# A change to a kernel

A Trainium2 kernel in Tile. Each change is traced through the code before it is run; then its result is given, and at the end why.

## The inputs

From the reference program:

~~~python
D_MODEL = 1024
BATCH = 1
SEQ = 1024
DEPTH = 2
N_MIXERS = 4
CONV_WIDTH = 3
CONV_DIM = D_MODEL
DIL_WINDOWS = (128, 512, 2048)
DIL_RATES = (1, 4, 16)
DIL_HEADS = 8
DIL_HEAD_DIM = D_MODEL // DIL_HEADS
DIL_DIM = DIL_HEADS * DIL_HEAD_DIM
SWA_HALF = 128
SWA_Q_HEADS = 16
SWA_KV_HEADS = 4
SWA_HEAD_DIM = 64
SWA_DIM = SWA_Q_HEADS * SWA_HEAD_DIM
DIFF_HEADS = 8
DIFF_HEAD_DIM = D_MODEL // (2 * DIFF_HEADS)
DIFF_DIM = DIFF_HEADS * 2 * DIFF_HEAD_DIM
Q_BLOCK = 128
ROPE_THETA = 10000.0
NORM_EPS = 1e-6
SUBLN_EPS = 1e-5
NEG_INF = -1e30
DEPTH_2 = 1
N_MIXERS_2 = 2
N_A_LAYERS = (DEPTH_2 + N_MIXERS_2 - 1) // N_MIXERS_2
N_B_LAYERS = DEPTH_2 // N_MIXERS_2
A_HEADS = D_MODEL // 128
A_HEAD_DIM = 128
A_V_DIM = 128
Q_RANK = 256
KV_RANK = 256
IDX_HEADS = 8
IDX_DIM = 64
TOPK_MAX = 256
A_IN = Q_RANK + KV_RANK + IDX_DIM + IDX_HEADS
NUM_BUCKETS = 32
MAX_DISTANCE = 128
G_HEADS = 4
G_KD = D_MODEL // 2
G_VD = D_MODEL
G_DK = G_KD // G_HEADS
G_DV = G_VD // G_HEADS
def setup_inputs(seed=0):
    out = dict(first_inputs(seed))
    for name, value in second_inputs(seed + 1).items():
        if name != "x":
            out[name + "_2"] = value
    return out
def setup_inputs(seed=0):
    import zlib
    import numpy as np
    out = dict(_drawn_inputs(seed))
    spreads = {}
    factors = {'norm_g': 4.194,
     'rel_bias_2': 4.321,
     'a_g_cq_2': 4.285,
     'a_g_ckv_2': 3.426,
     'g_mix_2': 3.22,
     'f_conv_b_2': 6.746}
    for name, (base, spread) in spreads.items():
        noise = np.random.default_rng([zlib.crc32(name.encode()), seed]).standard_normal(out[name].shape)
        drawn = base * np.exp(spread * noise) if base else spread * noise
        out[name] = __import__('jax').numpy.asarray(drawn.astype(out[name].dtype))
    for name, factor in factors.items():
        out[name] = (out[name] * factor).astype(out[name].dtype)
    return out
~~~

## The kernel

This version passes the check below. Parts that the changes do not touch are left out, as marked.

~~~python
import math
from contextlib import nullcontext
from itertools import chain
import numpy as np
S = 1024
D = 1024
EPS = 1e-6
NEG = -1e30
DFF = 2816
NF = DFF // 128
HEADS = 8
def _blocks(w):
    k, n = w.shape
    return np.ascontiguousarray(w.reshape(k // 128, 128, n // 128, 128).transpose(2, 1, 0, 3))
def _cols(v):
    return np.ascontiguousarray(v.reshape(-1, 128).T)
COLS = {}
def _host(inp):
    f = lambda n: np.asarray(inp[n])
    ins = {}
    ins["xT"] = np.ascontiguousarray(f("x")[0].T).reshape(8, 128, S)
    ins["crow"] = np.ascontiguousarray(np.concatenate([f("c"), f("c_2")], 0))
    parts = {
        "cc": _cols(f("c")[0]),
        "b0": _cols(f("b_mod")[0]), "b1": _cols(f("b_mod")[1]), "b2": _cols(f("ada_b_2")[0]),
        "g0": _cols(f("norm_g")[0]), "g1": _cols(f("norm_g")[1]), "gf": _cols(f("final_g")),
        "gm": _cols(f("g_mix_2")[0]), "gn": _cols(f("g_ffn_2")[0]), "go": _cols(f("g_final_2")),
        "ck0": _cols(f("conv_k")[0, 0]), "ck1": _cols(f("conv_k")[0, 1]),
# ... lines 29 to 91 left out
class Arena:
    FRESH = 16
    SMALL = 2
    def __init__(self, pages, make):
        self.make = make
        self.words = pages
        self.pages = [[None, None, [(0, n, 0)]] for n in pages]
        self.clock = 0
        self.left = self.low = sum(pages)
    @staticmethod
    def runs(gaps, words):
        for i in range(len(gaps)):
            _, n, stamp = gaps[i]
            j = i
            while n < words and j + 1 < len(gaps) and gaps[j + 1][0] == gaps[i][0] + n:
                j += 1
                n += gaps[j][1]
                stamp = max(stamp, gaps[j][2])
            if n >= words:
                yield stamp, n - words, i, j
    def new(self, words, rounded=False):
        words = (words + 7) // 8 * 8
        best = None
        for at, (kind, _, gaps) in enumerate(self.pages):
            if (at < self.SMALL) != (words <= 288):
                continue
            big = self.words[at] > 1024 >= words
            empty = sum(g[1] for g in gaps) == self.words[at]
            if kind == rounded:
                for stamp, waste, i, j in self.runs(gaps, words):
                    key = (big, self.clock - stamp < self.FRESH and stamp > 0, stamp, waste)
                    if best is None or key < best[0]:
                        best = key, at, i, j
            elif empty and self.words[at] >= words:
                stamp = max(g[2] for g in gaps)
                key = (big, self.clock - stamp < self.FRESH and stamp > 0, stamp + self.FRESH,
                       0)
                if best is None or key < best[0]:
                    best = key, at, 0, len(gaps) - 1
        if best is None:
            raise MemoryError(f"{words} of {self.left} words left: "
                              f"{[(p[0], [g[:2] for g in p[2]]) for p in self.pages]}")
        _, page, i, j = best
        p = self.pages[page]
        gaps = p[2]
        if p[0] != rounded:
            p[0], p[1] = rounded, self.make(page, self.words[page])
        at = gaps[i][0]
        rest = gaps[j][0] + gaps[j][1] - at - words
        gaps[i:j + 1] = [(at + words, rest, gaps[j][2])] if rest else []
        self.left -= words
        self.low = min(self.low, self.left)
        return Buf(self, page, p[1], at, words)
    def free(self, buf):
        self.clock += 1
        self.left += buf.n
        gaps = self.pages[buf.page][2]
        gaps.append((buf.at, buf.n, self.clock))
        gaps.sort()
class Buf:
    def __init__(self, arena, page, tiles, at, n):
        self.arena, self.page, self.at, self.n = arena, page, at, n
        f, r, b = tiles
        self.f = f[:, at:at + n]
        self.r = r[:, at:at + n]
        self.b = b[:, 2 * at:2 * (at + n)]
    def free(self):
        self.arena.free(self)
def emit(tc, I, OUT):
# ... lines 161 to 165 left out
    BF = mybir.dt.bfloat16
    AF, OP, AX = mybir.ActivationFunctionType, mybir.AluOpType, mybir.AxisListType
    T, V, A, G = nc.tensor, nc.vector, nc.scalar, nc.gpsimd
    dma = nc.sync.dma_start
    PS, DR = bass.MemoryType.PSUM, bass.MemoryType.DRAM
    sp = tc.tile_pool(name="sb", bufs=1)
    pp = tc.tile_pool(name="ps", bufs=1, space=PS)
    dp = tc.tile_pool(name="dr", bufs=1, space=DR)
    with sp as sp, pp as pp, dp as dp:
        serial = [0]
        banks = {"mm": [0, 1, 2], "ps": [3, 4, 5], "po": [6, 7]}
        def psum(tag):
            serial[0] += 1
            ring = banks[tag]
            ring.append(ring.pop(0))
            return pp.tile([128, 512], F32, name=f"p{serial[0]}", tag=f"bank{ring[-1]}")
        def dram(shape, dtype=F32):
            serial[0] += 1
            return dp.tile(list(shape), dtype, name=f"d{serial[0]}")
        def views(t):
            return t, t.bitcast(F32R), t.bitcast(BF)
        NRING = 3
        wring = []
        for j in range(3):
            t = views(sp.tile([128, 1024 * NRING], F32, name=f"wring{j}"))
            wring.append([Buf(None, None, t, 1024 * i, 1024) for i in range(NRING)])
        words = (tile.free_sbuf_bytes_per_partition(tc) - 256) // 4 // 8 * 8
        pages = [1024] * 2 + [1152] * 5
        pages += [1024] * ((words - sum(pages)) // 1024)
        def page_tile(i, n):
            serial[0] += 1
            return views(sp.tile([128, n], F32, name=f"page{serial[0]}", tag=f"page{i}"))
        ar = Arena(pages, page_tile)
        lastn = {}
        def mm(out, l, r, start, stop):
            lastn["mm"] = T.matmul(out, lhsT=l, rhs=r, start=start, stop=stop)
            return lastn["mm"]
# ... lines 203 to 206 left out
        G.affine_select(ident, ident, pattern=[[1, 128]], compare_op=OP.is_equal, fill=0.0,
                        base=0, channel_multiplier=-1)
# ... lines 209 to 215 left out
        def load_sil(i):
            sil[i], row = ar.new(1024), ar.new(1024)
            dma(row.f[0:1], I["crow"][i:i + 1])
            for j in range(2):
                p = psum("ps")
                mm(p, ones[0:1], row.f[0:1, 512 * j:512 * j + 512], True, True)
                A.activation(sil[i].f[:, 512 * j:512 * j + 512], p, AF.Silu)
            row.free()
# ... lines 224 to 226 left out
        mods = ar.new(96).f
        scol = ar.new(32).f
        ends0 = {}
        def modblock(j, b, ring):
            w = ring[b % len(ring)]
            m = mods[:, 8 * j + b:8 * j + b + 1]
            at = COLS["b0"][0] + 8 * j + b
            if "x" in ends0:
                with tc.issue_after(ends0["x"].ins):
                    dma(w.f, I["wmod"][8 * j + b - 8])
            else:
                dma(w.f, I["wmod"][8 * j + b - 8])
            V.scalar_tensor_tensor(w.f, w.f, 1.0, sil[j // 6].f, op0=OP.mult, op1=OP.mult,
                                   accum_out=m)
            V.tensor_add(m, m, colt[:, at:at + 1])
        def shiftblock(b, ring):
            w = ring[b % len(ring)]
            wv = w.f.rearrange("p (k m) -> p k m", k=8)
            ends0["mod"] = dma(wv, I["wshift"][b])
            p = psum("ps")
            for k in range(8):
                mm(p[:, 0:1], wv[:, k], silc[:, k:k + 1], k == 0, k == 7)
            at = COLS["b0"][0] + b
            A.activation(mods[:, b:b + 1], p[:, 0:1], AF.Identity, bias=colt[:, at:at + 1])
        mring = []
        def modvec(j):
            for b in range(8):
                modblock(j, b, mring)
        def scale_col(i, gain, j):
            o = scol[:, 8 * i:8 * i + 8]
            V.scalar_tensor_tensor(o, mods[:, 8 * j:8 * j + 8], 1.0, gain, op0=OP.add,
                                   op1=OP.mult)
            return o
        wat = [0]
        def weight(src, k=8, m=128, lo_engine=None):
            i = wat[0] % NRING
            wat[0] += 1
            n = k * m
            raw, hi, lo = (wring[j][i] for j in range(3))
            v = lambda a: a[:, :n].rearrange("p (k m) -> p k m", k=k)
            dma(v(raw.f), src)
            A.activation(hi.r[:, :n], raw.f[:, :n], AF.Copy)
            (lo_engine or G).tensor_sub(lo.r[:, :n], raw.f[:, :n], hi.f[:, :n])
            return v(hi.r), v(lo.r)
        def split(hi, lo, src, hi_buf_f=None, engine=None):
            n = src.shape[-1]
            A.activation(hi.r[:, :n], src, AF.Copy)
            (engine or V).tensor_sub(lo.r[:, :n], src, hi.f[:, :n])
        def gemm(w, h, chunks, m=128, tag="mm"):
            whi, wlo = w
            out = {c: psum(tag) for c in chunks}
            kn = whi.shape[1]
            for c in chunks:
                for k in range(kn):
                    hi, lo = h[k][c]
                    mm(out[c][:m], whi[:, k], hi.r, k == 0, False)
                    mm(out[c][:m], whi[:, k], lo.r, False, False)
                    mm(out[c][:m], wlo[:, k], hi.r, False, k == kn - 1)
            return out
        def mm3(out, w, x, first, last):
            mm(out, w[0], x[0], first, False)
            mm(out, w[0], x[1], False, False)
            mm(out, w[1], x[0], False, last)
        def rr(pair):
            return pair[0].r, pair[1].r
        def new2(n=512):
            return ar.new(n, True), ar.new(n, True)
        def rstd_cols(ssum, dim, n=4):
            p = psum("ps")
            for t in range(n):
                mm(p[:, t:t + 1], ssum[:, 128 * t:128 * t + 128], ones[:, 0:1], True, True)
            b = ar.new(8)
            lastn[1] = V.tensor_scalar(b.f[:, 0:n], p[:, 0:n], 1.0 / dim, EPS, op0=OP.mult,
                                       op1=OP.add)
            G.tensor_tensor(b.f[:, 4:4 + n], b.f[:, 0:n], half[:, 0:n], op=OP.pow)
            return b
        def spread(cols, n=4):
            dg = ar.new(128 * n)
            V.tensor_tensor(dg.f.rearrange("p (t n) -> p t n", t=n),
                            ident.unsqueeze(1).to_broadcast([128, n, 128]),
                            cols.unsqueeze(2).to_broadcast([128, n, 128]), op=OP.mult)
            p = psum("ps")[:, :128 * n]
            lastn[2] = mm(p, ones, dg.f, True, True)
            dg.free()
            return p
        def square_sum(acc, x, k, engine=G, tl=slice(0, 512)):
            if k == 0:
                A.activation(acc.f[:, tl], x[:, tl], AF.Square)
                return
            sq = ar.new(512)
            A.activation(sq.f[:, tl], x[:, tl], AF.Square)
            (V if k == 7 else engine).tensor_add(acc.f[:, tl], acc.f[:, tl], sq.f[:, tl])
            sq.free()
        def norm_apply(x, y, bc, s, b, hi, lo, engine):
            pin = lows[-3] if len(lows) >= 3 else None
            with tc.issue_after(pin.ins) if pin else nullcontext():
                lastn[0] = V.scalar_tensor_tensor(y.f, x.f, s, bc, op0=OP.mult, op1=OP.mult)
            if engine is V:
                A.activation(hi.r, y.f, AF.Identity, bias=b)
                lows.append(V.scalar_tensor_tensor(lo.r, y.f, b, hi.f, op0=OP.add,
                                                   op1=OP.subtract))
            else:
                A.activation(y.f, y.f, AF.Identity, bias=b)
                split(hi, lo, y.f, engine=engine)
        lows = []
        def norm_stats(acc):
            r = rstd_cols(acc.f, D)
            acc.free()
            bc = spread(r.f[:, 4:8])
            r.free()
            return bc
        def norm_h(xs, acc, s, b, H, c, bc=None):
            bc = norm_stats(acc) if bc is None else bc
            for k in range(8):
                H[k][c] = new2()
                norm_apply(xs[k], xs[k], bc, s[:, k:k + 1], b[:, k:k + 1], *H[k][c],
                           G if k % 2 else V)
                xs[k].free()
        def free_h(H, c):
            for k in range(len(H)):
                for b in H[k][c]:
                    b.free()
                H[k][c] = None
        CH = lambda c: slice(512 * c, 512 * c + 512)
        def alternate(*gens):
            gens = [iter(g) for g in gens]
            while gens:
                for g in list(gens):
                    try:
                        next(g)
                    except StopIteration:
                        gens.remove(g)
        def drive(gen):
            while True:
                try:
                    next(gen)
                except StopIteration as e:
                    return e.value
        def take(gen, n):
            for _ in range(n):
                next(gen)
        class Steps:
            def __init__(self, gen):
                self.gen, self.done, self.value = gen, False, None
            def go(self, n=1):
                for _ in range(n):
                    if not self.done:
                        try:
                            next(self.gen)
                        except StopIteration as e:
                            self.done, self.value = True, e.value
            def finish(self):
                while not self.done:
                    self.go()
                return self.value
        LOOK = 2
        H = [[None, None] for _ in range(8)]
        s0 = scol[:, 0:8]
        Y = [[None, None] for _ in range(8)]
        ck = [col("ck0"), col("ck1"), col("ck2")]
        xbuf = [[ar.new(512) for _ in range(8)] for _ in range(2)]
        def load_x(c):
            xs, acc = [], ar.new(512)
            for k in range(8):
                x = xbuf[c][k]
                last = dma(x.f, I["xT"][k, :, CH(c)])
                square_sum(acc, x.f, k, engine=V)
                xs.append(x)
            if c:
                ends0["x"] = last
            return xs, acc
        own = []
        def weight0(i, j):
            raw, hi, lo = ar.new(1024), *new2(1024)
            dma(raw.f.rearrange("p (k m) -> p k m", k=8), I["w0i"][8 * i + j])
            A.activation(hi.r, raw.f, AF.Copy)
            V.tensor_sub(lo.r, raw.f, hi.f)
            raw.free()
            own.extend((hi, lo))
            return tuple(b.r.rearrange("p (k m) -> p k m", k=8) for b in (hi, lo))
        def conv_cx(j, chunks, t, ws=None, pc=None, px=None):
            wc, wx = ws or (weight(I["w0i"][8 + j]), weight(I["w0i"][16 + j]))
            pc = pc or gemm(wc, H, chunks)
            px = px or gemm(wx, H, chunks, tag="po")
            for c in chunks:
                cs = ar.new(512)
                A.activation(cs.f, pc[c], AF.Copy)
                V.tensor_mul(t.f[:, 1 + 512 * c:513 + 512 * c], cs.f, px[c])
                cs.free()
        def conv_zb(j, chunks, sz, ws=None, pz=None, pb=None):
            wz, wb = ws or (weight(I["w0i"][24 + j]), None)
            pz = pz or gemm(wz, H, chunks)
            for c in chunks:
                sz[c] = ar.new(512)
                A.activation(sz[c].f, pz[c], AF.Silu)
            pb = pb or gemm(wb or weight(I["w0i"][j]), H, chunks, tag="po")
            for c in chunks:
                V.tensor_mul(sz[c].f, sz[c].f, pb[c])
        def conv_out(j, t, sz):
            for c in range(2):
                u = ar.new(512)
                tv = lambda d: t.f[:, 512 * c + d:512 * c + d + 512]
                kc = lambda d: ck[d][:, j:j + 1]
                A.activation(u.f, tv(1), AF.Copy, scale=kc(1))
                V.scalar_tensor_tensor(u.f, tv(0), kc(0), u.f, op0=OP.mult, op1=OP.add)
                V.scalar_tensor_tensor(u.f, tv(2), kc(2), u.f, op0=OP.mult, op1=OP.add)
                V.tensor_mul(u.f, u.f, sz[c].f)
                Y[j][c] = new2()
                split(*Y[j][c], u.f, engine=G)
                u.free()
                sz[c].free()
            t.free()
        def new_t():
            t = ar.new(1026)
            V.memset(t.f[:, 0:1], 0.0)
            V.memset(t.f[:, 1025:1026], 0.0)
            return t, [None, None]
# ... lines 444 to 490 left out
        for b in own:
            b.free()
        mring.extend(ar.new(1024) for _ in range(3))
        conv_out(0, *ts[0])
        pending = [2, 3, 4, 5, 6, 7, 8, 9, 10, 11]
# ... lines 496 to 500 left out
            if j == 7:
                free_h(H, 0)
                free_h(H, 1)
            conv_out(j, t, sz)
            for _ in range(2 if j in (1, 3, 5) else 1):
                modvec(pending.pop(0))
        def weight_own(src, bufs):
            raw, hi, lo = ar.new(1024), *new2(1024)
            dma(raw.f.rearrange("p (k m) -> p k m", k=8), src)
            A.activation(hi.r, raw.f, AF.Copy)
            G.tensor_sub(lo.r, raw.f, hi.f)
            raw.free()
            bufs.extend((hi, lo))
            return tuple(b.r.rearrange("p (k m) -> p k m", k=8) for b in (hi, lo))
        def outproj(win, Y, c, gate, xold, xnew, each, apart=()):
            for k in range(8):
                mine = []
                w = weight_own(win[k], mine) if k in apart else weight(win[k])
                p = gemm(w, Y, (c,))[c]
                for b in mine:
                    b.free()
                lastn[3] = lastn["mm"]
                xo = ar.new(512)
                dma(xo.f, xold[k, :, CH(c)])
                V.scalar_tensor_tensor(xo.f, p, gate[:, k:k + 1], xo.f, op0=OP.mult, op1=OP.add)
                if xnew is not None:
                    dma(xnew[k, :, CH(c)], xo.f)
                each(k, xo)
                yield
        for b in mring + sil:
            b.free()
        X1 = dram([8, 128, S])
        s1 = scale_col(1, col("g1"), 4)
        wv = {}
        def value_weights(i):
            wv[i] = []
            for kk in range(4):
                raw, w = ar.new(1024), new2(1024)
                dma(raw.f.rearrange("p (k n) -> p k n", k=2), I["w1v"][i, kk])
                split(*w, raw.f, engine=V if kk % 2 else G)
                raw.free()
                wv[i].append(w)
        H = [[None, None] for _ in range(8)]
        for c in range(2):
            if c == 1:
                value_weights(0)
            xs, acc = [], ar.new(512)
            def each(k, x):
                square_sum(acc, x.f, k)
                xs.append(x)
            drive(outproj(I["w0o"], Y, c, mods[:, 16:24], I["xT"], X1, each))
            free_h(Y, c)
            norm_h(xs, acc, s1, mods[:, 24:32], H, c)
        scale = 128.0 ** -0.5
        rope = [ar.new(S) for _ in range(2)]
        mask1 = [ar.new(768) for _ in range(2)]
        for i in range(2):
# ... lines 558 to 560 left out
        m12 = [mask1[1].f[:, 384 * i:384 * i + 384] for i in range(2)]
        yscr = dram([8, 128, S])
        Yc = [[None, None] for _ in range(8)]
        def rotate(p, c, out):
            sw = ar.new(512)
            A.activation(sw.f[0:64], p[64:128], AF.Copy)
            A.activation(sw.f[64:128], p[0:64], AF.Copy)
            G.tensor_mul(sw.f, sw.f, rope[1].f[:, CH(c)])
# ... lines 569 to 581 left out
        def block(i):
            turn[0] += 1
            return gemm(weight(I["w1i"][i]), H, (0, 1), tag="po" if turn[0] % 2 == 0 else "mm")
        def attend(h, q, k, vs, sz):
# ... lines 586 to 590 left out
            for jj in range(4):
                p = psum("ps")
                for i in range(2):
                    J = 2 * jj + i
# ... lines 595 to 597 left out
                for i in range(2):
                    J = 2 * jj + i
# ... lines 600 to 605 left out
                for i in range(2):
                    J = 2 * jj + i
# ... lines 608 to 676 left out
            def turned(tiles):
                p = psum("ps")
                for i, tile_ in enumerate(tiles):
                    T.transpose(p[:, 128 * i:128 * i + 128], tile_, ident)
                pt = new2()
                A.activation(pt[0].r, p, AF.Copy)
                V.tensor_sub(pt[1].r, p, pt[0].f)
                return pt
# ... lines 685 to 701 left out
            def banded(i):
                s0 = lambda J, kk: S0[J // 2].f[:, 256 * (J % 2) + 128 * kk:
                                                256 * (J % 2) + 128 * kk + 128]
                pt = turned([s0((i - 1) % 8, 1), s0(i, 0), s0(i + 1, 1), s0(i + 2, 0)])
                p = psum("ps")
                for a in range(2):
                    tl = slice(256 * a, 256 * a + 256)
                    mm3(p[:, tl], v0(i + 2 * a), tuple(v[:, tl] for v in rr(pt)), True, True)
                for b in pt:
                    b.free()
                return p
# ... lines 713 to 757 left out
        for h in range(HEADS):
            q = [new2(S), new2(S), (ar.new(S),)]
            k = [new2(S + 128), new2(S), (ar.new(S),)]
            for b in k[0]:
                for at in (0, 64 + S):
                    G.tensor_copy(b.r[:, at:at + 64], blank)
            for g in range(3):
                for t, off, pad in ((q, 0, 0), (k, 24, 64)):
                    p = block(off + 8 * g + h)
                    for c in range(2):
                        if g == 0:
                            at = lambda v: v[:, pad + 512 * c:pad + 512 * c + 512]
                        else:
                            at = lambda v: v.rearrange("p (j n) -> p n j",
                                                       j=8)[:, 64 * c:64 * c + 64]
                        b = t[g]
                        rotate(p[c], c, (at(b[0].f),) if g == 2 else
                               (at(b[0].r), at(b[1].r), at(b[0].f)))
            vs = []
            for src in (vd[h, 0:S].rearrange("(t p) n -> p t n", p=128),
                        vd[h, 64:64 + S].rearrange("(p t) n -> p t n", t=8)):
                raw = ar.new(S)
                dma(raw.f.rearrange("p (t n) -> p t n", n=128), src)
                vs.append(new2(S))
                split(*vs[-1], raw.f, engine=V if len(vs) == 2 else G)
                raw.free()
            p = block(56 + h)
            if h == HEADS - 1:
                free_h(H, 0)
                free_h(H, 1)
            sz = ar.new(S)
            for c in range(2):
                A.activation(sz.f[:, CH(c)], p[c], AF.Tanh, scale=0.5)
                V.scalar_tensor_tensor(sz.f[:, CH(c)], sz.f[:, CH(c)], 1.0, p[c], op0=OP.add,
                                       op1=OP.mult)
            attend(h, q, k, vs, sz)
        for b in rope + mask1:
            b.free()
        banks["mm"].append(banks["ps"].pop(0))
        banks["mm"].append(banks["po"].pop(0))
        banks["mm"].append(banks["po"].pop(0))
        XF = dram([8, 128, S])
        fg2 = scol[:, 24:32]
        V.tensor_mul(fg2, col("gf"), col("gf"))
        s2 = scale_col(2, col("gm"), 7)
        V.tensor_mul(s2, s2, col("gf"))
        H2 = [[None, None] for _ in range(8)]
        def load_y(src, Y, c):
            for k in range(len(Y)):
                if Y[k][c] is not None:
                    continue
                y = ar.new(512)
                dma(y.f, src[k, :, CH(c)])
                Y[k][c] = new2()
                split(*Y[k][c], y.f, engine=G if k % 2 else V)
                y.free()
        def finish_layer1(c):
            xs, acc, acc2 = [], ar.new(512), ar.new(512)
            def each(k, x):
                sq = ar.new(512)
                A.activation(sq.f, x.f, AF.Square)
                fk = fg2[:, k:k + 1]
                if k == 0:
                    V.tensor_copy(acc.f, sq.f)
                    V.tensor_scalar(acc2.f, sq.f, fk, None, op0=OP.mult)
                else:
                    (V if k == 7 else G).tensor_add(acc.f, acc.f, sq.f)
                    V.scalar_tensor_tensor(acc2.f, sq.f, fk, acc2.f, op0=OP.mult, op1=OP.add)
                sq.free()
                xs.append(x)
            for _ in outproj(I["w1o"], Yc, c, mods[:, 40:48], X1, None, each,
                             () if c else (3,)):
                yield
            free_h(Yc, c)
            r1 = rstd_cols(acc.f, D)
            p = psum("ps")
            for t in range(4):
                mm(p[:, t:t + 1], acc2.f[:, 128 * t:128 * t + 128], ones[:, 0:1], True, True)
# ... lines 836 to 907 left out
        def project(c):
            xs = []
            def normed(which, gain):
                acc = ar.new(512)
                for i in range(2):
                    square_sum(acc, xs[which + i].f, i)
                r = rstd_cols(acc.f, 256)
                acc.free()
                bc = spread(r.f[:, 4:8])
                r.free()
                for i in range(2):
                    x = xs[which + i]
                    V.scalar_tensor_tensor(x.f, x.f, gain[:, i:i + 1], bc, op0=OP.mult,
                                           op1=OP.mult)
                    if which == 0:
                        cq[i][c] = new2()
                        split(*cq[i][c], x.f)
                        x.free()
                    else:
                        kv = new2()
                        split(*kv, x.f, engine=G)
                        x.free()
                        ckv[c] = (ckv[c] or []) + [kv]
            def block(b):
                p = gemm(weight(I["w2i"][b]), H2, (c,))[c]
                x = ar.new(512)
                A.activation(x.f, p, AF.Copy)
                xs.append(x)
            for b in range(2):
                block(b)
                yield
            normed(0, col("gq"))
            p = gemm(weight(I["w2k"], 8, 72), H2, (c,), 72)[c]
            kx = ar.new(512)
            A.activation(kx.f[0:72], p[:72], AF.Copy)
            for half_ in (0, 64):
                A.activation(kh.r[half_:half_ + 64, CH(c)], p[0:64], AF.Copy)
                V.tensor_sub(kl.r[half_:half_ + 64, CH(c)], p[0:64], kh.f[0:64, CH(c)])
            p = psum("ps")
# ... lines 947 to 950 left out
            pw = p[:, 0:288].rearrange("p (t n) -> p t n", n=72)[:, :, 64:72]
            wv = lambda b: b.f[:, 32 * c:32 * c + 32].rearrange("p (t n) -> p t n", n=8)
            A.activation(wv(wabs), pw, AF.Abs, scale=HEADS ** -0.5 * 64 ** -0.5)
            A.activation(wv(wsgn), pw, AF.Sign)
            yield
            for b in range(2, 4):
                block(b)
                yield
            free_h(H2, c)
            whi, wlo = weight(I["w2q"], 2, 512)
            for b in range(4):
                cs = slice(128 * b, 128 * b + 128)
                p = gemm((whi[:, :, cs], wlo[:, :, cs]), cq, (c,))[c]
                for i in range(2):
                    t = ar.new(512, True)
                    src = p[64 * i:64 * i + 64]
                    A.activation(t.r[0:64], src, AF.Copy)
                    V.tensor_sub(t.r[64:128], src, t.f[0:64])
                    qs[2 * b + i][c] = t
            yield
            normed(2, col("gkv"))
        def keys(c):
            def put(p, dst):
                x = ar.new(1024, True)
                A.activation(x.r[:, 0:512], p, AF.Copy)
                V.tensor_sub(x.r[:, 512:1024], p, x.f[:, 0:512])
                dma(*dst(x.f))
                x.free()
            for i in range(2):
                whi, wlo = weight(I["w2uk"][i])
                for h in range(4):
                    p = psum("mm")
                    for ct in range(2):
                        mm3(p, (whi[:, 2 * h + ct], wlo[:, 2 * h + ct]), rr(ckv[c][ct]),
                            ct == 0, ct == 1)
                    put(p, lambda v: (keysd[4 * i + h, :, :, CH(c)],
                                      v.rearrange("p (l n) -> p l n", l=2)))
                    yield
            for i in range(2):
                whi, wlo = weight(I["w2uv"][i], 2, 512)
                for t in range(4):
                    p = psum("mm")
                    for ct in range(2):
                        tok = tuple(v[:, 128 * t:128 * t + 128] for v in rr(ckv[c][ct]))
                        mm3(p, tok, (whi[:, ct], wlo[:, ct]), ct == 0, ct == 1)
                    put(p, lambda v: (
                        valsd[4 * i:4 * i + 4, :, :, 4 * c + t].rearrange("h p l n -> p l h n"),
                        v.rearrange("p (l h n) -> p l h n", l=2, h=4)))
                    yield
            for b in ckv[c]:
                for x in b:
# ... lines 1002 to 1034 left out
        def topk(scs, on_act=False):
# ... lines 1036 to 1041 left out
            def count(limit):
                for i, sc in enumerate(scs):
                    one = cnt[:, i:i + 1]
                    at = limit if isinstance(limit, float) else limit[:, i:i + 1]
                    if on_act:
                        A.activation(junk.b[:, 0:sc.n], sc.f, AF.Sign, scale=-1.0, bias=at,
                                     accum_out=one)
                    else:
                        V.tensor_scalar(junk.b[:, 0:sc.n], sc.f, at, None, op0=OP.is_ge,
                                        op1=OP.add, accum_out=one)
            def decide(value):
                if not on_act:
                    V.tensor_scalar(d, cnt, 256.0, value, op0=OP.is_lt, op1=OP.mult)
                    return
                for i, sc in enumerate(scs):
                    V.tensor_scalar(d[:, i:i + 1], cnt[:, i:i + 1], sc.n - 511.0, value,
                                    op0=OP.is_gt, op1=OP.mult)
# ... lines 1059 to 1072 left out
            for i, sc in enumerate(scs):
# ... lines 1074 to 1096 left out
                G.tensor_scalar(mask.b[:, :m], gt.f, -NEG, NEG, op0=OP.mult, op1=OP.add)
                masks.append(mask)
                for b in (gt, eq, cum, sc):
                    b.free()
# ... lines 1101 to 1103 left out
        SD = 128.0 ** -0.5
        pieces = {0: [(0, 256)], 1: [(0, 256)], 2: [(0, 384)], 3: [(0, 512)],
                  4: [(0, 384), (384, 256)], 5: [(0, 512), (512, 256)],
                  6: [(0, 512), (512, 384)], 7: [(0, 512), (512, 512)]}
        Y2 = [[None, None] for _ in range(HEADS)]
        yscr2 = dram([8, 128, S])
        ends = {}
        def head_query(c, h, state):
            n = 512 * (c + 1)
            raw, w = ar.new(296), new2(296)
            dma(raw.f[:, 0:256], I["w2uq"][h])
            split(*w, raw.f[:, 0:256], engine=G)
            raw.free()
            p = psum("ps" if h >= LOOK or c else "po")
            for i in range(2):
                mm3(p, tuple(v[:, 128 * i:128 * i + 128] for v in rr(w)), rr(cq[i][c]), i == 0,
                    i == 1)
            for b in w:
                b.free()
            q = new2()
            A.activation(q[0].r, p, AF.Copy, scale=SD)
            V.scalar_tensor_tensor(q[1].r, p, SD, q[0].f, op0=OP.mult, op1=OP.subtract)
            kb, vb = new2(n), new2(n)
            for i in range(2):
                G.dma_start(kb[i].r, keysd[h, :, i, 0:n].bitcast(F32R))
                G.dma_start(vb[i].r.rearrange("p (t n) -> p t n", n=128),
                            valsd[h, :, i, 0:n // 128].bitcast(F32R))
            state[h] = q, kb, vb
            yield
# ... lines 1133 to 1217 left out
        def attention(c, masks):
# ... lines 1219 to 1232 left out
            for i in range(2):
                for b in cq[i][c]:
                    b.free()
        X3 = dram([8, 128, S])
        H3 = [[None, None] for _ in range(8)]
        def finish_dsa(c, rest=()):
            load_y(yscr2, Y2, c)
            acc = ar.new(512)
            xs = []
            def each(k, x):
                square_sum(acc, x.f, k)
                xs.append(x)
            drive(outproj(I["w2o"], Y2, c, mods[:, 64:72], XF, X3, each))
            free_h(Y2, c)
            with tc.issue_after(lastn[3].ins):
                for _ in rest:
                    pass
            norm_h(xs, acc, s3, mods[:, 72:80], H3, c)
        s3 = scale_col(0, col("gn"), 10)
        fk = [col("fk0"), col("fk1"), col("fk2")]
        gscr = dram([NF, 128, S])
        edge = ar.new(2 * NF)
        def ffn_in(c, ubuf, g2):
            for f in range(NF):
                u, g = ubuf.f[:, 520 * (f % 2):520 * (f % 2) + 514], g2[f % 2]
                w = weight(I["w3i"][f])
                pin = ends.get((1, f - 14)) if c == 0 else None
                with tc.issue_after(pin.ins) if pin else nullcontext():
                    pu = gemm(w, H3, (c,))[c]
                ed = edge.f[:, 2 * f:2 * f + 2]
                if c == 0:
                    V.memset(u[:, 0:2], 0.0)
                else:
                    V.tensor_copy(u[:, 0:2], ed)
                A.activation(u[:, 2:514], pu, AF.Copy)
                if c == 0:
                    V.tensor_copy(ed, u[:, 512:514])
                pv = gemm(weight(I["w3i"][NF + f]), H3, (c,))[c]
                tv = lambda d: u[:, d:d + 512]
                kc = lambda d: fk[d][:, f:f + 1]
                V.tensor_scalar(g.f[:, :512], tv(2), kc(2), col("fb")[:, f:f + 1], op0=OP.mult,
                                op1=OP.add)
                V.scalar_tensor_tensor(g.f[:, :512], tv(1), kc(1), g.f[:, :512], op0=OP.mult,
                                       op1=OP.add)
                V.scalar_tensor_tensor(g.f[:, :512], tv(0), kc(0), g.f[:, :512], op0=OP.mult,
                                       op1=OP.add)
                A.activation(g.f[:, :512], g.f[:, :512], AF.Gelu)
                V.tensor_mul(g.f[:, :512], g.f[:, :512], pv)
                dma(gscr[f, :, CH(c)], g.f[:, :512])
            free_h(H3, c)
        Gt = [[None, None] for _ in range(NF)]
        def ffn_out(c):
            load_y(gscr, Gt, c)
            acc = ar.new(512)
            xs = []
            parts = [(0, 8), (8, 8), (16, 6)]
            def accumulate(p, w, a, n, tl):
                for f in range(n):
                    hi, lo = (v[:, tl] for v in rr(Gt[a + f][c]))
                    mm(p[:, tl], w[0][:, f], hi, a + f == 0, False)
                    mm(p[:, tl], w[0][:, f], lo, False, False)
                    mm(p[:, tl], w[1][:, f], hi, False, a + f == NF - 1)
            def finish(p, k, x, tl):
                V.scalar_tensor_tensor(x.f[:, tl], p[:, tl], mods[:, 88 + k:89 + k], x.f[:, tl],
                                       op0=OP.mult, op1=OP.add)
                square_sum(acc, x.f, k, tl=tl)
                A.activation(x.f[:, tl], x.f[:, tl], AF.Copy, scale=col("go")[:, k:k + 1])
            def stats(tl):
                n = (tl.stop - tl.start) // 128
                r = rstd_cols(acc.f[:, tl], D, n)
                bc = spread(r.f[:, 4:4 + n], n)
                r.free()
                return bc
            def put(tl, ks, bc, engine=V):
                for k in ks:
                    x = xs[k].f[:, tl]
                    engine.tensor_tensor(x, x, bc, op=OP.mult)
                    dma(OUT[k, :, 512 * c + tl.start:512 * c + tl.stop], x)
            whole = slice(0, 512)
            halves = slice(0, 256), slice(256, 512)
            for k in range(8):
                p = psum("mm")
                x = ar.new(512)
                xs.append(x)
                dma(x.f, X3[k, :, CH(c)])
                if k < 7 or c == 0:
                    for a, n in parts:
                        accumulate(p, weight(I["w3o"][k][:, a:a + n], n), a, n, whole)
                    finish(p, k, x, whole)
                else:
                    ws = [(weight(I["w3o"][k][:, a:a + n], n), a, n) for a, n in parts]
                    for w in ws:
                        accumulate(p, *w, halves[0])
                    finish(p, k, x, halves[0])
                    bc = stats(halves[0])
                    b = ar.new(256)
                    A.activation(b.f, bc, AF.Copy)
                    put(halves[0], range(3), b.f, G)
                    for w in ws:
                        accumulate(p, *w, halves[1])
                    finish(p, k, x, halves[1])
                    bc = stats(halves[1])
                    with tc.issue_after(lastn[1].ins):
# ... lines 1336 to 1362 left out
        def late_scores(ts):
            for t in ts:
                drive(scores(t, "mm", sc[t - 4], ring))
            if 7 in ts:
                for h in range(HEADS):
                    qs[h][1].free()
                for b in [kh, kl] + ring:
                    b.free()
# ... lines 1371 to 1397 left out
def kernel(**inputs):
# ... lines 1399 to 1405 left out
    I = {k: nc.dram_tensor(k, v.shape, F32, kind="ExternalInput").ap() for k, v in ins.items()}
    out = nc.dram_tensor("outT", (8, 128, S), F32, kind="ExternalOutput").ap()
# ... lines 1408 to 1413 left out
~~~

## The check

Each version is built for the chip and then run in the instruction-level simulator with its race detector on. The run must end, and the outputs must be finite and agree with the reference within bounds. A version can fail by a data race, a semaphore race, a deadlock, NaN or inf, wrong values, a read of memory that it has not written, or a refusal by the build. The simulator fills memory that was never written with NaN and refuses most reads of bytes that still belong to an earlier tile. Tile gives a tile its slot at its first write; tiles of one tag take their slots in the order in which the code first writes them, while other ready work may be reordered; a deadlock over slots is found when the kernel is built. The race detector takes semaphore waits and drains, with what follows from them, as order. Queue order serves between TensorE's matmuls and transposes, except in the row-tile case below; on another engine it does not order a compute instruction's write after an earlier compute instruction's read, whatever the distance. It also counts as data races, when nothing orders them, two engines on one PSUM bank and 32-partition quadrant, reads included; two matmuls from different row tiles of one tiling mode into one bank and quadrant; and two Pool instructions in which different Q7 cores both read or both write the same 16 partitions, the cores being counted from each operand's start partition. A wait on an engine's compute instruction covers its earlier compute instructions. Most reads of SBUF or PSUM bytes last written under another tensor's name are refused, padding included.

## Change 1, to the kernel above

~~~diff
--- before.py
+++ after.py
@@ -185,10 +185,12 @@
         def views(t):
             return t, t.bitcast(F32R), t.bitcast(BF)
         NRING = 3
-        wring = []
-        for j in range(3):
-            t = views(sp.tile([128, 1024 * NRING], F32, name=f"wring{j}"))
-            wring.append([Buf(None, None, t, 1024 * i, 1024) for i in range(NRING)])
+        pair = lambda t, i: tuple(Buf(None, None, t, 2048 * i + 1024 * j, 1024) for j in range(2))
+        t = views(sp.tile([128, 2048 * NRING], F32, name="wring"))
+        wring = [pair(t, i) for i in range(NRING)]
+        pairs = [t[0][:, 2048 * i:2048 * i + 2048] for i in range(NRING)]
+        wraw = views(sp.tile([128, 1024 * NRING], F32, name="wraw", tag="wraw"))
+        wraw = [Buf(None, None, wraw, 1024 * i, 1024) for i in range(NRING)]
         words = (tile.free_sbuf_bytes_per_partition(tc) - 256) // 4 // 8 * 8
         pages = [1024] * 2 + [1152] * 5
         pages += [1024] * ((words - sum(pages)) // 1024)
@@ -258,12 +260,46 @@
                                    op1=OP.mult)
             return o
         wat = [0]
+        class Ready:
+            def __init__(self, t):
+                self.t = t
+        def ready(names):
+            for name in names:
+                if name == "w3o":
+                    srcs = {(k, a): I[name][k][:, a:a + m] for k in range(8)
+                            for a, m in ((0, 8), (8, 8), (16, 6))}
+                elif name in ("w2k", "w2q"):
+                    srcs = {0: I[name]}
+                else:
+                    srcs = {i: I[name][i] for i in range(I[name].shape[0])}
+                prepared[name] = {}
+                for i, src in srcs.items():
+                    n = math.prod(src.shape[1:])
+                    raw, hi = ar.new(n), ar.new(n)
+                    flat = raw.f[:, :n]
+                    if len(src.shape) == 3:
+                        flat = flat.rearrange("p (k m) -> p k m", k=src.shape[1])
+                    dma(flat, src)
+                    A.activation(hi.r[:, :n], raw.f[:, :n], AF.Copy)
+                    V.tensor_sub(raw.r[:, :n], raw.f[:, :n], hi.f[:, :n])
+                    t = dram([128, 2, n])
+                    dma(t[:, 0], hi.f[:, :n])
+                    dma(t[:, 1], raw.f[:, :n])
+                    prepared[name][i] = Ready(t)
+                    raw.free()
+                    hi.free()
+                    yield
+        prepared = {}
         def weight(src, k=8, m=128, lo_engine=None):
-            i = wat[0] % NRING
+            i = wat[0] % len(wring)
             wat[0] += 1
             n = k * m
-            raw, hi, lo = (wring[j][i] for j in range(3))
+            hi, lo = wring[i]
             v = lambda a: a[:, :n].rearrange("p (k m) -> p k m", k=k)
+            if isinstance(src, Ready):
+                dma(pairs[i].rearrange("p (l n) -> p l n", l=2)[:, :, :n], src.t)
+                return v(hi.r), v(lo.r)
+            raw = wraw[i]
             dma(v(raw.f), src)
             A.activation(hi.r[:, :n], raw.f[:, :n], AF.Copy)
             (lo_engine or G).tensor_sub(lo.r[:, :n], raw.f[:, :n], hi.f[:, :n])
@@ -504,21 +540,10 @@
             conv_out(j, t, sz)
             for _ in range(2 if j in (1, 3, 5) else 1):
                 modvec(pending.pop(0))
-        def weight_own(src, bufs):
-            raw, hi, lo = ar.new(1024), *new2(1024)
-            dma(raw.f.rearrange("p (k m) -> p k m", k=8), src)
-            A.activation(hi.r, raw.f, AF.Copy)
-            G.tensor_sub(lo.r, raw.f, hi.f)
-            raw.free()
-            bufs.extend((hi, lo))
-            return tuple(b.r.rearrange("p (k m) -> p k m", k=8) for b in (hi, lo))
-        def outproj(win, Y, c, gate, xold, xnew, each, apart=()):
+        later = Steps(ready(["w1o", "w2i", "w2k", "w2q", "w2uk", "w2uv", "w2uq", "w2o", "w3i", "w3o"]))
+        def outproj(win, Y, c, gate, xold, xnew, each):
             for k in range(8):
-                mine = []
-                w = weight_own(win[k], mine) if k in apart else weight(win[k])
-                p = gemm(w, Y, (c,))[c]
-                for b in mine:
-                    b.free()
+                p = gemm(weight(win[k]), Y, (c,))[c]
                 lastn[3] = lastn["mm"]
                 xo = ar.new(512)
                 dma(xo.f, xold[k, :, CH(c)])
@@ -548,6 +573,7 @@
             def each(k, x):
                 square_sum(acc, x.f, k)
                 xs.append(x)
+                later.go()
             drive(outproj(I["w0o"], Y, c, mods[:, 16:24], I["xT"], X1, each))
             free_h(Y, c)
             norm_h(xs, acc, s1, mods[:, 24:32], H, c)
@@ -764,6 +790,7 @@
             for g in range(3):
                 for t, off, pad in ((q, 0, 0), (k, 24, 64)):
                     p = block(off + 8 * g + h)
+                    later.go()
                     for c in range(2):
                         if g == 0:
                             at = lambda v: v[:, pad + 512 * c:pad + 512 * c + 512]
@@ -782,6 +809,7 @@
                 split(*vs[-1], raw.f, engine=V if len(vs) == 2 else G)
                 raw.free()
             p = block(56 + h)
+            later.go(2)
             if h == HEADS - 1:
                 free_h(H, 0)
                 free_h(H, 1)
@@ -791,8 +819,13 @@
                 V.scalar_tensor_tensor(sz.f[:, CH(c)], sz.f[:, CH(c)], 1.0, p[c], op0=OP.add,
                                        op1=OP.mult)
             attend(h, q, k, vs, sz)
+            later.go(3)
+        later.finish()
         for b in rope + mask1:
             b.free()
+        t = views(sp.tile([128, 1024 * NRING], F32, name="wring2", tag="wraw"))
+        wring.append(pair(t, 0))
+        pairs.append(t[0][:, 0:2048])
         banks["mm"].append(banks["ps"].pop(0))
         banks["mm"].append(banks["po"].pop(0))
         banks["mm"].append(banks["po"].pop(0))
@@ -825,8 +858,7 @@
                     V.scalar_tensor_tensor(acc2.f, sq.f, fk, acc2.f, op0=OP.mult, op1=OP.add)
                 sq.free()
                 xs.append(x)
-            for _ in outproj(I["w1o"], Yc, c, mods[:, 40:48], X1, None, each,
-                             () if c else (3,)):
+            for _ in outproj(prepared["w1o"], Yc, c, mods[:, 40:48], X1, None, each):
                 yield
             free_h(Yc, c)
             r1 = rstd_cols(acc.f, D)
@@ -929,7 +961,7 @@
                         x.free()
                         ckv[c] = (ckv[c] or []) + [kv]
             def block(b):
-                p = gemm(weight(I["w2i"][b]), H2, (c,))[c]
+                p = gemm(weight(prepared["w2i"][b]), H2, (c,))[c]
                 x = ar.new(512)
                 A.activation(x.f, p, AF.Copy)
                 xs.append(x)
@@ -937,7 +969,7 @@
                 block(b)
                 yield
             normed(0, col("gq"))
-            p = gemm(weight(I["w2k"], 8, 72), H2, (c,), 72)[c]
+            p = gemm(weight(prepared["w2k"][0], 8, 72), H2, (c,), 72)[c]
             kx = ar.new(512)
             A.activation(kx.f[0:72], p[:72], AF.Copy)
             for half_ in (0, 64):
@@ -957,7 +989,7 @@
                 block(b)
                 yield
             free_h(H2, c)
-            whi, wlo = weight(I["w2q"], 2, 512)
+            whi, wlo = weight(prepared["w2q"][0], 2, 512)
             for b in range(4):
                 cs = slice(128 * b, 128 * b + 128)
                 p = gemm((whi[:, :, cs], wlo[:, :, cs]), cq, (c,))[c]
@@ -977,7 +1009,7 @@
                 dma(*dst(x.f))
                 x.free()
             for i in range(2):
-                whi, wlo = weight(I["w2uk"][i])
+                whi, wlo = weight(prepared["w2uk"][i])
                 for h in range(4):
                     p = psum("mm")
                     for ct in range(2):
@@ -987,7 +1019,7 @@
                                       v.rearrange("p (l n) -> p l n", l=2)))
                     yield
             for i in range(2):
-                whi, wlo = weight(I["w2uv"][i], 2, 512)
+                whi, wlo = weight(prepared["w2uv"][i], 2, 512)
                 for t in range(4):
                     p = psum("mm")
                     for ct in range(2):
@@ -1110,10 +1142,9 @@
         ends = {}
         def head_query(c, h, state):
             n = 512 * (c + 1)
-            raw, w = ar.new(296), new2(296)
-            dma(raw.f[:, 0:256], I["w2uq"][h])
-            split(*w, raw.f[:, 0:256], engine=G)
-            raw.free()
+            w = new2(296)
+            for i in range(2):
+                dma(w[i].f[:, 0:256], prepared["w2uq"][h].t[:, i])
             p = psum("ps" if h >= LOOK or c else "po")
             for i in range(2):
                 mm3(p, tuple(v[:, 128 * i:128 * i + 128] for v in rr(w)), rr(cq[i][c]), i == 0,
@@ -1242,7 +1273,7 @@
             def each(k, x):
                 square_sum(acc, x.f, k)
                 xs.append(x)
-            drive(outproj(I["w2o"], Y2, c, mods[:, 64:72], XF, X3, each))
+            drive(outproj(prepared["w2o"], Y2, c, mods[:, 64:72], XF, X3, each))
             free_h(Y2, c)
             with tc.issue_after(lastn[3].ins):
                 for _ in rest:
@@ -1255,7 +1286,7 @@
         def ffn_in(c, ubuf, g2):
             for f in range(NF):
                 u, g = ubuf.f[:, 520 * (f % 2):520 * (f % 2) + 514], g2[f % 2]
-                w = weight(I["w3i"][f])
+                w = weight(prepared["w3i"][f])
                 pin = ends.get((1, f - 14)) if c == 0 else None
                 with tc.issue_after(pin.ins) if pin else nullcontext():
                     pu = gemm(w, H3, (c,))[c]
@@ -1267,7 +1298,7 @@
                 A.activation(u[:, 2:514], pu, AF.Copy)
                 if c == 0:
                     V.tensor_copy(ed, u[:, 512:514])
-                pv = gemm(weight(I["w3i"][NF + f]), H3, (c,))[c]
+                pv = gemm(weight(prepared["w3i"][NF + f]), H3, (c,))[c]
                 tv = lambda d: u[:, d:d + 512]
                 kc = lambda d: fk[d][:, f:f + 1]
                 V.tensor_scalar(g.f[:, :512], tv(2), kc(2), col("fb")[:, f:f + 1], op0=OP.mult,
@@ -1317,10 +1348,10 @@
                 dma(x.f, X3[k, :, CH(c)])
                 if k < 7 or c == 0:
                     for a, n in parts:
-                        accumulate(p, weight(I["w3o"][k][:, a:a + n], n), a, n, whole)
+                        accumulate(p, weight(prepared["w3o"][k, a], n), a, n, whole)
                     finish(p, k, x, whole)
                 else:
-                    ws = [(weight(I["w3o"][k][:, a:a + n], n), a, n) for a, n in parts]
+                    ws = [(weight(prepared["w3o"][k, a], n), a, n) for a, n in parts]
                     for w in ws:
                         accumulate(p, *w, halves[0])
                     finish(p, k, x, halves[0])
~~~

### Trace

**Step 1: the hunks in order.**
- Ring setup: three tiles `wring0..2`, one each for raw, hi and lo, become one tile `wring` of 6144 words holding hi/lo pairs, plus F32 views `pairs` and a tile `wraw` of 3072 words, tag `wraw`.
- `Ready`, `ready`, `prepared`: new. Each later weight is split early and stored in a DRAM tile `[128, 2, n]`.
- `weight`: slot is `wat[0] % len(wring)`; a `Ready` source is loaded by one sync DMA into `pairs[i]`.
- `weight_own` and `apart` are removed; `later = Steps(ready([...]))`.
- `later.go` in layer 0's `each` and in the head loop; `later.finish()` after it.
- `wring2` is allocated under tag `wraw` as a fourth pair.
- Uses of w1o, w2i, w2k, w2q, w2uk, w2uv, w2o, w3i and w3o take `prepared[...]`.
- `head_query`: raw and split are replaced by two sync DMAs into `w[i].f`.

**Step 2: ring geometry.** `pair(t, i)` starts at `2048 * i + 1024 * j`. Trip 0: words 0 and 1024. Trip 1: 2048 and 3072. Trip 2: 4096 and 5120, ending at 6144, the tile's width. `pairs[2]` is 4096:6144. Raw slots are 0, 1024 and 2048 of 3072 words. The total is 9216 words, as before, so `words` does not shrink.

**Step 3: does `ready` produce every key used?** Counts: w1o 8, w2i 4, w2k 1, w2q 1, w2uk 2, w2uv 2, w2uq 8, w2o 8, w3i 44, w3o 24, in all 102. The calls give 16 in layer 0, then 6 + 2 + 3 = 11 per head for 8 heads, 88; 104 cover 102, and `later.finish()` drains the rest anyway. Keys: `prepared["w3o"][k, a]` uses (k, 0), (k, 8), (k, 16), all made. `prepared["w2k"][0]` comes from `srcs = {0: I[name]}`. `outproj` indexes `win[k]`, and the dict has 0 to 7. `prepared = {}` runs before the first `next`. No key is missing.

**Step 4: are the prepared shapes consistent?** w2uk has n = 1024; w2k has 8 * 72 = 576; the last w3o part has 6 * 128 = 768; w2uq has 256 and a two-dimensional source, so the rearrange is skipped. The load `pairs[i].rearrange("p (l n) -> p l n", l=2)[:, :, :n]` gives [128, 2, n], matching `src.t`. For n = 576, hi lands at words 0:576 and lo at 1024:1600, where `v(hi.r)` and `v(lo.r)` read `[:, :n]`. Words beyond n are not read.

**Step 5: can the early split race?** `dma(flat, src)`, then ScalarE writes hi, VectorE rewrites `raw.r` from `raw.f` in place over the same elements, then two DMAs store them. Tile tracks each read-after-write and the reuse after `raw.free()`. The DRAM tile `t` is written in both halves before its load, and Tile places the semaphores. Removing `weight_own` takes no manual wait away. Arena space during `attend` cannot be formed, because its allocations are left out.

**Step 6: does the tag reuse deadlock?** `wring2` has tag `wraw` in a pool with `bufs=1`, so its first write waits for the last access to `wraw`. After `later.finish()` the printed `weight` calls all take `Ready`, which returns before `raw = wraw[i]`. The last w1i split does not depend on `wring2`. With four slots, `ws` in `ffn_out` holds three weights at once, fewer than four. On the printed lines this closes; calls in left-out regions are not guessed at.

**Step 7: is the dtype of the new loads legal for the matmuls that read them?** The load writes `pairs[i]`, made from `t[0]`, and `views` returns `t, t.bitcast(F32R), t.bitcast(BF)`. So `t[0]` is plain F32, and `src.t` comes from `dram([128, 2, n])` with the F32 default. The instruction that fills the operand is an F32-to-F32 copy. `weight` then returns `v(hi.r), v(lo.r)`, which `gemm` passes as F32R stationary operands: `mm(out[c][:m], whi[:, k], hi.r, ...)`.

How does the rest of the kernel fill F32R operands? `split` writes `hi.r` and `lo.r`; `turned` writes `pt[0].r`; `new2` asks the arena for `rounded=True`, and `Arena.new` calls `self.make` for a fresh tile whenever a page changes between rounded and not. The old ring kept raw in a tensor of its own, away from hi and lo. Most telling are the key loads: `G.dma_start(kb[i].r, keysd[h, :, i, 0:n].bitcast(F32R))`. They bitcast both ends to F32R although the bytes are already rounded, and use the GpSimd queue. The Trainium skill's page on DMA says that a float32r source is read as float32, so a float32r destination always casts, and that a cast is SWDGE only. That cost is paid for a destination declared F32R.

The pattern implies that the builder wants every producer of an F32R matmul operand to write F32R. The Trainium skill does not state that check, so this is inferred from the code's bookkeeping. Numerically the bytes are sound: hi was rounded by `A.activation(hi.r[:, :n], ...)` and lo by `V.tensor_sub(raw.r[:, :n], ...)`, and a plain copy keeps them. The trouble is the declared dtype of the writer, not the values.

**Step 8: the second site.** In `head_query`, `w = new2(296)` takes rounded pages, and `dma(w[i].f[:, 0:256], prepared["w2uq"][h].t[:, i])` writes them as F32. Then `mm3` reads `v[:, 128 * i:128 * i + 128] for v in rr(w)`, and `rr` returns `.r`. This is the first printed plain-F32 write into pages requested as rounded. It has the same fault as step 7, with no F32R writer left for w.

**Step 9: mixing in `ready`.** `raw, hi = ar.new(n), ar.new(n)` are non-rounded pages; they are written through `.r` but read only by VectorE and DMA, never by a matmul. A dtype rule on matmul operands does not touch them. The 256-word w2uq buffers go to the two small pages, the larger ones elsewhere.

**Step 10: weighing.** Order, keys, geometry and slot reuse hold on the printed lines. The weakest place is the F32 sync DMA into `pairs[i]` and `w[i].f` feeding F32R matmuls. If the builder applies the rounding rule to DMA producers, as the `kb[i].r` loads with their bitcast indicate, the build stops before any simulation, on every schedule. If it exempts DMAs, the values are already rounded and the version would likely pass. Arena exhaustion during the heads would also be met in the build. The forecast is a refusal by the build.

Verdict before the run: the build refuses it (chance of passing: 27 in 100).

### Result

The version passed the check. It also gave the right result on a Trainium2 chip.

## Why change 1 passed

A near version was refused by the build:

~~~text
ValueError: only gpsimd can initiate dmas that cast (dtypes that differ, or float32r to float32r), but attempted to cast in_=AP(tensor=Tile(name='d165_2554', shape=VecI64([128, 2, 1024]), dtype=dt.float32r, base_partition=0, manual_sbuf_range=None, manual_base_name=None, donated_from=None), offset=0, ap=[[2048, 128], [1024, 2], [1, 1024]], const_val=None, runtime_checks=(), dep_tracking_offset=None) to out=AP(tensor=Tile(name='wring_63', shape=VecI64([128, 6144]), dtype=dt.float32r, base_partition=0, manual_sbuf_range=None, manual_base_name=None, donated_from=None), offset=0, ap=[[6144, 128], [1024, 2], [1, 1024]], const_val=None, runtime_checks=(), dep_tracking_offset=None)
[cut]
~~~

From that version to this one (the hunks that bear on the fault; 11 others are left out):

~~~diff
--- before.py
+++ after.py
@@ -189,5 +189,5 @@
         t = views(sp.tile([128, 2048 * NRING], F32, name="wring"))
         wring = [pair(t, i) for i in range(NRING)]
-        pairs = [t[1][:, 2048 * i:2048 * i + 2048] for i in range(NRING)]
+        pairs = [t[0][:, 2048 * i:2048 * i + 2048] for i in range(NRING)]
         wraw = views(sp.tile([128, 1024 * NRING], F32, name="wraw", tag="wraw"))
         wraw = [Buf(None, None, wraw, 1024 * i, 1024) for i in range(NRING)]
@@ -298,5 +298,5 @@
             v = lambda a: a[:, :n].rearrange("p (k m) -> p k m", k=k)
             if isinstance(src, Ready):
-                dma(pairs[i].rearrange("p (l n) -> p l n", l=2)[:, :, :n], src.t.bitcast(F32R))
+                dma(pairs[i].rearrange("p (l n) -> p l n", l=2)[:, :, :n], src.t)
                 return v(hi.r), v(lo.r)
             raw = wraw[i]
@@ -826,5 +826,5 @@
         t = views(sp.tile([128, 1024 * NRING], F32, name="wring2", tag="wraw"))
         wring.append(pair(t, 0))
-        pairs.append(t[1][:, 0:2048])
+        pairs.append(t[0][:, 0:2048])
         banks["mm"].append(banks["ps"].pop(0))
         banks["mm"].append(banks["po"].pop(0))
@@ -1145,5 +1145,5 @@
             w = new2(296)
             for i in range(2):
-                dma(w[i].r[:, 0:256], parts["w2uq"][h].t[:, i].bitcast(F32R))
+                dma(w[i].f[:, 0:256], prepared["w2uq"][h].t[:, i])
             p = psum("ps" if h >= LOOK or c else "po")
             for i in range(2):
@@ -1349,8 +1349,8 @@
                 if k < 7 or c == 0:
                     for a, n in parts:
-                        accumulate(p, weight(parts["w3o"][k, a], n), a, n, whole)
+                        accumulate(p, weight(prepared["w3o"][k, a], n), a, n, whole)
                     finish(p, k, x, whole)
                 else:
-                    ws = [(weight(parts["w3o"][k, a], n), a, n) for a, n in parts]
+                    ws = [(weight(prepared["w3o"][k, a], n), a, n) for a, n in parts]
                     for w in ws:
                         accumulate(p, *w, halves[0])
~~~

The easiest place to break is the load of a prepared weight, `dma(pairs[i].rearrange("p (l n) -> p l n", l=2)[:, :, :n], src.t)`. Since `dma = nc.sync.dma_start`, both ends must stay F32. `pairs` is built from `t[0]`, the F32 view, and `dram` defaults to F32. Only the matmul side uses `v(hi.r)`.

The near version took `t[1]` and `src.t.bitcast(F32R)`. Its message names a float32r tile of `[128, 2, 1024]` copied to `wring_63` and says only gpsimd may start a DMA that casts, "float32r to float32r" included. The deciding rule comes from the message; the Trainium skill's DMA page agrees: a float32r destination always casts, and casts are SWDGE only. The `head_query` load was changed likewise, `w[i].r` to `w[i].f`; likely it broke the same rule, but the build stopped before showing that.

The values stay right because rounding precedes the store: `A.activation(hi.r[:, :n], ...)` and `V.tensor_sub(raw.r[:, :n], ...)` write F32R, and plain copies keep the bytes. The pass shows that this build accepts F32 DMA loads into these operands.

The rename to `prepared` also matters: in `ffn_out` the local list `parts = [(0, 8), (8, 8), (16, 6)]` hides the outer dict, so `parts["w3o"]` would index a list by a string (not run).

The trace in hindsight. Step 7 went wrong. It cited that a float32r destination always casts and that casts are SWDGE only, then drew the opposite conclusion: "The pattern implies that the builder wants every producer of an F32R matmul operand to write F32R". That check was inferred from `rounded=True` and the `kb[i].r` loads.

The `kb[i].r` loads are on `G.dma_start`, where the cast is allowed, while the new loads are on `nc.sync`, where only the F32 form is. Step 8 repeated the inference for `w[i].f`, and step 10 rested the forecast on it. The pass refutes both sites.

The counts hold: 102 prepared blocks against 16 + 88 = 104 calls, and 6144 + 3072 = 9216 ring words. Step 7's point that a plain copy keeps the rounded values was correct and is why the values stay right; the loads meet the cast rule because both ends are F32 on the sync queue. Step 3 did not name the local `parts` in `ffn_out`, which the name `prepared` avoids. Step 9 says that the buffers in `ready` are read only by VectorE and DMA, but ScalarE also reads `raw.f` in `A.activation(hi.r[:, :n], raw.f[:, :n], AF.Copy)`; its point that no matmul reads them stands.

To carry over. When a DMA on the sync queue loads a float32r matmul operand straight from a DRAM tile that the kernel itself wrote, as here, check that both of its ends are F32 views and that the bytes were rounded before they were stored. A producer rule guessed from the code's bookkeeping is a separate question from the cast rule that the skill states; here it did not hold for these F32 loads from DRAM tiles.
